# A change to a kernel

A Trainium2 kernel in Tile. Each change is traced through the code before it is run; then its result is given, and at the end why.

## The inputs

From the reference program:

~~~python
D_MODEL = 1024
BATCH = 1
SEQ = 256
DEPTH = 2
N_A_LAYERS = (DEPTH + 1) // 2
N_B_LAYERS = DEPTH - N_A_LAYERS
HEAD_DIM = 64
MEM_HEADS = 4
MEM_WIDTH = MEM_HEADS * HEAD_DIM
PRIMARY_WIDTH = D_MODEL - MEM_WIDTH
B_HEADS = PRIMARY_WIDTH // HEAD_DIM
CONV_CH = PRIMARY_WIDTH
CONV_WIDTH = 31
D_FF = 256 * ((8 * D_MODEL // 3 + 255) // 256)
MOBA_BLOCK = 256
MOBA_TOPK = 3
Q_CHUNK = 16
ROPE_THETA = 500000.0
ROPE_DIM = HEAD_DIM // 4
EPS = 1e-6
kernel_name = 'conformer_conv_moba_yoco_hybrid'
_drawn_inputs = setup_inputs
def setup_inputs(seed: int = 0) -> dict:
    key = jax.random.key(seed)
    it = iter(jax.random.split(key, 64))
    def w(shape, fan_in):
        return jax.random.normal(next(it), shape, jnp.float32) * fan_in ** -0.5
    def gain(shape):
        return 1.0 + 0.01 * jax.random.normal(next(it), shape, jnp.float32)
    def bias(shape):
        return 0.01 * jax.random.normal(next(it), shape, jnp.float32)
    x = jax.random.normal(next(it), (BATCH, SEQ, D_MODEL), jnp.float32)
    mem = jax.random.normal(next(it), (BATCH, 256, D_MODEL), jnp.float32)
    offsets = jax.random.randint(next(it), (BATCH, 1), 0, 8192, dtype=jnp.int32)
    positions = (offsets + jnp.arange(SEQ, dtype=jnp.int32)[None, :]).astype(jnp.int32)
    return {
        'x': x, 'mem': mem, 'positions': positions,
        'ffn1_norm_g': gain((DEPTH, D_MODEL)),
        'ffn1_w_gate': w((DEPTH, D_MODEL, D_FF), D_MODEL),
        'ffn1_w_up': w((DEPTH, D_MODEL, D_FF), D_MODEL),
        'ffn1_w_down': w((DEPTH, D_FF, D_MODEL), D_FF),
        'mix_norm_g': gain((DEPTH, D_MODEL)),
        'mem_norm_g': gain((DEPTH, D_MODEL)),
        'w_mem_kv': w((DEPTH, D_MODEL, 2 * MEM_WIDTH), D_MODEL),
        'mem_q_norm_g': gain((DEPTH, HEAD_DIM)),
        'mem_k_norm_g': gain((DEPTH, HEAD_DIM)),
        'w_o': w((DEPTH, PRIMARY_WIDTH + MEM_WIDTH, D_MODEL), PRIMARY_WIDTH + MEM_WIDTH),
        'ffn2_norm_g': gain((DEPTH, D_MODEL)),
        'ffn2_w_gate': w((DEPTH, D_MODEL, D_FF), D_MODEL),
        'ffn2_w_up': w((DEPTH, D_MODEL, D_FF), D_MODEL),
        'ffn2_w_down': w((DEPTH, D_FF, D_MODEL), D_FF),
        'a_w_in': w((N_A_LAYERS, D_MODEL, 2 * CONV_CH + MEM_WIDTH), D_MODEL),
        'a_dw_kernel': w((N_A_LAYERS, CONV_WIDTH, 1, CONV_CH), CONV_WIDTH),
        'a_dw_bias': bias((N_A_LAYERS, CONV_CH)),
        'a_ln_g': gain((N_A_LAYERS, CONV_CH)),
        'a_ln_b': bias((N_A_LAYERS, CONV_CH)),
        'kv_norm_g': gain((D_MODEL,)),
        'w_kv': w((D_MODEL, 2 * PRIMARY_WIDTH), D_MODEL),
        'k_norm_g': gain((HEAD_DIM,)),
        'b_w_in': w((N_B_LAYERS, D_MODEL, PRIMARY_WIDTH + MEM_WIDTH), D_MODEL),
        'b_q_norm_g': gain((N_B_LAYERS, HEAD_DIM)),
    }
def setup_inputs(seed=0):
    import zlib
    import numpy as np
    out = dict(_drawn_inputs(seed))
    spreads = {}
    factors = {'ffn1_norm_g': 8.0,
     'mix_norm_g': 8.0,
     'mem_norm_g': 8.0,
     'mem_q_norm_g': 8.0,
     'mem_k_norm_g': 8.0,
     'ffn2_norm_g': 8.0,
     'a_dw_bias': 35.936,
     'a_ln_g': 64.0,
     'a_ln_b': 64.0,
     'kv_norm_g': 34.272,
     'k_norm_g': 35.813,
     'b_q_norm_g': 38.359}
    for name, (base, spread) in spreads.items():
        noise = np.random.default_rng([zlib.crc32(name.encode()), seed]).standard_normal(out[name].shape)
        drawn = base * np.exp(spread * noise) if base else spread * noise
        out[name] = __import__('jax').numpy.asarray(drawn.astype(out[name].dtype))
    for name, factor in factors.items():
        out[name] = (out[name] * factor).astype(out[name].dtype)
    return out
~~~

## The kernel

This version passes the check below. Parts that the changes do not touch are left out, as marked.

~~~python
from contextlib import ExitStack
import numpy as np
import concourse.bass as bass
import concourse.tile as tile
from concourse import mybir
from concourse._compat import with_exitstack
F32 = mybir.dt.float32
F32R = mybir.dt.float32r
BF16 = mybir.dt.bfloat16
I32 = mybir.dt.int32
AF = mybir.ActivationFunctionType
ALU = mybir.AluOpType
AX = mybir.AxisListType
P = 128
DM = 1024
KD = DM // P
SEQ = 256
NT = SEQ // P
DFF = 2816
KF = DFF // P
HD = 64
MEM_HEADS = 4
MW = MEM_HEADS * HD
PW = DM - MW
BH = PW // HD
NPAIR = BH // 2
CC = PW // P
TAPS = 31
PAD = TAPS - 1
ROT = 16
HALF = ROT // 2
EPS = 1e-6
SCALE = HD ** -0.5
CH = 2048
HC = 1024
# ... lines 36 to 41 stand in the diff
BLOCK = P - PAD
BLOCKS = (SEQ + BLOCK - 1) // BLOCK
WINDOWS = ((0, 0), (0, 1), (1, 1), (1, 2))
D_SPEC = 0
D_FWD = HC
D_INV = D_FWD + len(WINDOWS) * P
ND = D_INV + BLOCK
TERMS = 3 * 32
MEM_AT = 9
WIDE = HC + 64
TOKEN_AT = {**dict.fromkeys((*range(9, 11), *range(36, 44), *range(81, 87), *range(120, 124)), 40),
            35: 16}
MIX1 = """
# ... lines 55 to 65 stand in the diff
a5.lo x0.10 x1.10 e0.x e0.h e0.l e0.q x0.11 e2.x e2.q x1.11 lo15 e1.x e0.a hi16 lo16 x2.10 hi17 e3.x x3.11 lo17 e4.x
e2.a e1.h e1.l e3.q e3.a e3.h e3.l e2.h e1.q e1.a e2.l e4.q e4.h e4.a x3.10 e7.x e7.q e7.a e4.l e6.x e6.q e6.h x2.11
e5.x e5.h e5.q e6.l e6.a e5.a e5.l e7.h e7.l hi18 hi19 lo18 lo19
""".split()
AHEAD = 3
EARLY = 3
X_PIECES = [slice(0, 1), slice(1, 2), slice(2, 3), slice(3, 4), slice(4, 6), slice(6, 8)]
QUARTERS = [slice(i * CH // 4, (i + 1) * CH // 4) for i in range(4)]
HALVES = [slice(0, HC), slice(HC, CH)]
W_PIECES = [[slice(0, CH // 8), slice(CH // 8, CH // 4), *QUARTERS[1:]], HALVES, HALVES]
def x_columns(tiles):
    return slice(KD + tiles.start * SEQ if tiles.start else 0, KD + tiles.stop * SEQ)
ON_POOL = (("a1", 1), ("a3", 0), ("a3", 1), ("a4", 0), ("a4", 1), ("m0", 0))
ON_VECTOR = (("a0", 0), ("a1", 0), ("a3", 1), ("a4", 0), ("a5", 1), ("m0", 1))
OUT_KS = (6, 7, 0, 1, 2, 3, 4, 5)
INV_FREQ = [float.fromhex(h) for h in (
    "0x1.0000000000000p+0", "0x1.8d27600000000p-3", "0x1.3411900000000p-5", "0x1.ddee9e0000000p-8",
    "0x1.72ba420000000p-10", "0x1.1f91f00000000p-12", "0x1.be21880000000p-15", "0x1.5a0f4e0000000p-17")]
TWO_PI = 6.283185307179586
PI_1 = 6.28125
PI_2 = 0.0019340515136718750
PI_3 = TWO_PI - PI_1 - PI_2
ROUND = 12582912.0
V_FFN1, V_MIX, V_MEM, V_FFN2, V_KV = 0, 16, 32, 48, 64
V_CB = 72
V_LG = V_CB + CC
V_LB = V_LG + CC
V_QG = V_LB + CC
NV = V_QG + 2
G_MQ, G_MK, G_K, G_Q = 0, 1, 3, 4
NG = 5
C_ID, C_MASK, C_FREQ = 0, P, 2 * P
NCONST = 2 * P + HALF
@with_exitstack
def tile_kernel(ctx: ExitStack, tc: tile.TileContext, w, xT, memT, pos, vec, hg, const, spec, out):
    nc = tc.nc
    cp = ctx.enter_context(tc.tile_pool(name="cp", bufs=1))
# ... lines 103 to 109 left out
    cst = cp.tile([P, NCONST], F32, name="cst")
# ... lines 111 to 118 left out
    ident = cst[:, C_ID:C_ID + P]
# ... lines 120 to 122 left out
    for i in range(WARM):
        nc.tensor.matmul(pw[:, :2 * P], busy, busy[:, None, :].to_broadcast([P, 2, P]), start=True, stop=True)
# ... lines 125 to 127 left out
    state = {"chunk": 0, "half": 0, "raw": None, "order": "", "last": {}, "between": None, "made": [], "opens": None}
# ... lines 129 to 171 left out
    dve, act, gps = Ordered(nc.vector, "V"), Ordered(nc.scalar, "A"), Ordered(nc.gpsimd, "G")
    def A(i):
        return in_order("A", i)
    def V(i):
        return in_order("V", i)
# ... lines 177 to 184 left out
    def mmul(*a, **k):
        return in_order("P", nc.tensor.matmul(*a, **k))
    def transp(*a, **k):
        i = in_order("P", nc.tensor.transpose(*a, **k))
# ... lines 189 to 201 left out
    def half_hi():
# ... lines 203 to 206 left out
        at = slice(TOKEN_AT.get(n, 0), TOKEN_AT.get(n, 0) + HC)
        wh = wp.tile([P, WIDE], F32R, name=f"wh{n}_{h}", tag="wh", bufs=4)[:, at]
        wl = wp.tile([P, WIDE], F32R, name=f"wl{n}_{h}", tag="wl", bufs=4)[:, at]
# ... lines 210 to 212 left out
        def hi(s):
            state["act"] = act.activation(wh[:, s], raw[:, s], AF.Copy)
            return state["act"]
        def lo(s):
# ... lines 217 to 221 left out
        return wh, wl, parts, hi, lo
    def make(n):
        for _ in range(n):
            wh, wl, parts, hi, lo = half_hi()
            for s in parts:
                hi(s)
                lo(s)
# ... lines 229 to 244 left out
    def mm3(o, wt, y, k, first, last, **kw):
        h, l = wt
        i = mmul(o, h, by_turns(y[:, k, 0]), start=first, stop=False, **kw)
        mmul(o, h, by_turns(y[:, k, 1]), start=False, stop=False, **kw)
        mmul(o, l, by_turns(y[:, k, 0]), start=False, stop=last, **kw)
        return i
    def mm2(o, wt, y, k, first, last, turn=None):
        h, l = wt
        a = mmul(o, h, y[:, k].rearrange("p a (b s) -> p a s b", b=2), start=first, stop=False)
# ... lines 254 to 257 left out
        b = mmul(o[:, :SEQ], l, by_turns(y[:, k, 0]), start=False, stop=last)
# ... lines 259 to 263 left out
    def both_halves(name, o, tag):
# ... lines 265 to 267 left out
        dve.tensor_tensor(rows2(a), spread(o[:, :SEQ]), rows2(c), op=ALU.add)
        return a
    def mm3_tok(o, wh, wl, y, t, k, c, first, last):
        s = slice(t * P, (t + 1) * P)
        mmul(o, y[:, k, 0, s], by_turns(wh[:, c]), start=first, stop=False)
        mmul(o, y[:, k, 0, s], by_turns(wl[:, c]), start=False, stop=False)
        mmul(o, y[:, k, 1, s], by_turns(wh[:, c]), start=False, stop=last)
# ... lines 275 to 287 left out
    def square_sum(name, acc, src, first, adder=gps):
        if first:
            act.activation(acc, src, AF.Square)
        else:
            sq = tp.tile([P, SEQ], F32, name=name, tag="sq")
            act.activation(sq, src, AF.Square)
            adder.tensor_tensor(acc, acc, sq, op=ALU.add)
    def mean_cols(name, acc):
        pr = psum(name + "p", "aux", 2)
        for i in range(NT):
            mmul(pr[:, i:i + 1], acc[:, i * P:(i + 1) * P], onec, start=True, stop=True)
        v = tp.tile([P, NT], F32, name=name + "v", tag="rv")
        state["stat"] = dve.tensor_scalar(v, pr[:, :NT], EPS, None, op0=ALU.add)
# ... lines 301 to 310 left out
    def bcast_rows(name, r):
        pb = psum(name + "p", "aux", 2)
        for i in range(NT):
            transp(pb[:, i * P:(i + 1) * P], r[:, i:i + 1].to_broadcast([P, P]), ident)
# ... lines 315 to 320 left out
    def ffn(name, y, acc, nexts, store=False, quick=False, hook=None, after=None, hook_down=None, r=None, plan=None,
# ... lines 322 to 328 left out
        rb = None if r is None else bcast_rows(name + "nb", r)
# ... lines 330 to 333 left out
        def rows():
            norm["rb"] = bcast_rows(name + "nb", norm["r"])
# ... lines 336 to 354 left out
        for j in range(KF):
# ... lines 356 to 359 left out
            if first and j == 0:
# ... lines 361 to 366 left out
                behind(nc.scalar.dma_start(cst, const), state["act"])
                behind(nc.scalar.dma_start(vt[:, :V_CB], vec[:, :V_CB]), state["act"])
                sq = cp.tile([P, KD, SEQ], F32, name="sq0", tag="kv")
# ... lines 370 to 374 left out
                while n > 1:
                    n //= 2
                    add = dve.tensor_tensor(acc if n == 1 else sq[:, :n].rearrange("p k s -> p (k s)"),
                                                  sq[:, :n].rearrange("p k s -> p (k s)"),
                                                  sq[:, n:2 * n].rearrange("p k s -> p (k s)"), op=ALU.add)
                    if n == KD // 2:
                        behind(add, state["dve"])
# ... lines 382 to 385 left out
            else:
                at = ("sc", 2) if first and j == 2 else ()
                pg, pu = psum(f"{name}g{j}", *at), psum(f"{name}u{j}", *at)
# ... lines 389 to 423 left out
        for m in range(KD):
# ... lines 425 to 434 left out
            if store:
                dve.tensor_tensor(rows2(x[:, m]), spread(po[:, :SEQ]), rows2(x[:, m]), op=ALU.add)
                if both_sums:
                    c = tp.tile([P, SEQ], F32, name=f"{name}d{m}c", tag="cvq")
                    act.activation(rows2(c), spread(po[:, SEQ:]), AF.Copy)
                    dve.tensor_tensor(x[:, m], x[:, m], c, op=ALU.add)
# ... lines 441 to 448 left out
            dve.tensor_tensor(x[:, m], d, x[:, m], op=ALU.add)
# ... lines 450 to 457 left out
    def heads_norm(name, t, n):
# ... lines 459 to 461 left out
        dve.tensor_reduce(ms[:, :n], sq[:, :n * HD].rearrange("p (h d) -> p h d", d=HD), axis=AX.X, op=ALU.add)
        return ms
    def rope(name, q, cos, sin, a=None, b=None, on=lambda i: i):
# ... lines 465 to 468 left out
        def heads(table):
            return table[:, :, None, :].to_broadcast([P, n, h, table.shape[2]])
# ... lines 471 to 473 left out
        on(dve.tensor_tensor(q[:, :, :, :ROT], a, b, op=ALU.add))
    def gain_b(g, n):
        return gt[:, None, g * HD:(g + 1) * HD].to_broadcast([P, n, HD])
    def to_heads_T(name, src, dst, pair0, t, tag="aux", scale=1.0):
        pp = psum(name, tag, 2)
        for i in range(2):
            transp(pp[:, i * P:(i + 1) * P], src[:, i * P:(i + 1) * P], ident)
# ... lines 481 to 495 left out
    def keys(name, r, g, dst, pair0, rot, defer=None, gq=None, tag="aux"):
# ... lines 497 to 503 left out
        def normed(t, tt):
            ms = heads_norm(f"{name}s{t}", tt, 4)
            v = tp.tile([P, 4], F32, name=f"{name}v{t}", tag="hv")
            dve.tensor_scalar(v, ms, 1.0 / HD, EPS, op0=ALU.mult, op1=ALU.add)
# ... lines 508 to 510 left out
            dve.tensor_tensor(t3, t3, rk[:, :, None].to_broadcast([P, 4, HD]), op=ALU.mult)
            gps.tensor_tensor(t3, t3, gain_b(g, 4), op=ALU.mult)
            if rot:
                rope(f"{name}o{t}", t3[:, None], cosT[:, t:t + 1], sinT[:, t:t + 1])
# ... lines 515 to 518 left out
            else:
                defer.append(turn)
        use.taken_out, use.normed = taken_out, normed
        return use
    def values(name, r, dst, col0):
        def use(t, o):
            act.activation(dst[:, t, col0:col0 + MW], o, AF.Copy, scale=r[:, t:t + 1])
        return use
    def attend_pair(name, qT, kT, v, vcol0, pair, causal, tag, done, pr, pT, o_tag=("mm", 4), pp_tag="aux"):
        hs = [slice(e * HD, (e + 1) * HD) for e in range(2)]
        S = [psum(f"{name}s{e}", tag, 2) for e in range(2)]
        spans = ((0, P), (P, 3 * P)) if causal else ((0, SEQ), (SEQ, 2 * SEQ))
        width = spans[1][1]
        opened = []
        for t, (lo, hi) in enumerate(spans):
            for e in range(2):
                i = mmul(S[e][:, lo:hi], qT[hs[e], pair, t * P:(t + 1) * P], kT[hs[e], pair, :hi - lo],
                         start=t == 0 or not causal, stop=not causal, skip_group_check=causal)
# ... lines 537 to 546 stand in the diff
            if causal:
                for t, (lo, hi) in enumerate(spans):
                    in_order("V", dve.tensor_reduce(nb[e][:, t:t + 1], S[e][:, lo:hi], axis=AX.X, op=ALU.min))
            else:
                in_order("V", dve.tensor_reduce(nb[e], S[e].rearrange("p (t k) -> p t k", t=NT), axis=AX.X,
                                                      op=ALU.min))
        yield
        sm = [tp.tile([P, NT], F32, name=f"{name}u{e}", tag="sm", bufs=4) for e in range(2)]
        for e in range(2):
            for t, (lo, hi) in enumerate(spans):
                state["func"] = in_order("A", act.activation(
                    pr[e][:, lo:hi], S[e][:, lo:hi], AF.Exp, bias=nb[e][:, t:t + 1], scale=-1.0,
                    accum_out=sm[e][:, t:t + 1]))
        yield
        for e in range(2):
            rs = tp.tile([P, NT], F32, name=f"{name}rs{e}", tag="rs", bufs=4)
            in_order("V", dve.reciprocal(rs, sm[e]))
            for t, (lo, hi) in enumerate(spans):
                in_order("V", dve.tensor_scalar(pr[e][:, lo:hi], pr[e][:, lo:hi], rs[:, t:t + 1], None,
# ... lines 566 to 568 left out
        if causal:
# ... lines 570 to 572 left out
        for e in range(2):
            for src, dst in blocks:
                transp(pp[e][:, dst:dst + P], pr[e][:, src:src + P], ident)
        yield
        in_order("A", act.activation(pT[0][:, :width], pp[0][:, :width], AF.Copy))
        if causal:
            in_order("A", act.activation(pT[1][:, :width], pp[1][:, :width], AF.Copy))
        else:
            in_order("V", dve.tensor_copy(pT[1][:, :width], pp[1][:, :width]))
# ... lines 582 to 584 left out
        for e in range(2):
            mmul(o[hs[e], :SEQ], v[:, 0, vc[e]], pT[e][:, :SEQ], start=True, stop=False)
        for e in range(2):
            if causal:
                mmul(o[hs[e], P:SEQ], v[:, 1, vc[e]], pT[e][:, SEQ:SEQ + P], start=False, stop=True)
            else:
                mmul(o[hs[e], :SEQ], v[:, 1, vc[e]], pT[e][:, SEQ:], start=False, stop=True)
# ... lines 592 to 595 left out
        for _ in range(n):
# ... lines 597 to 620 left out
    def out_end(m, o, ys, acc, g, name):
        dve.tensor_tensor(x[:, m], o, x[:, m], op=ALU.add)
# ... lines 623 to 626 left out
    for k in range(KD):
        h, l = scaled_split(y, x[:, k], k, None, k % 2 == 0)
        if k == 0:
            state["opens"] = l
            wh, wl, parts, hi, lo = half_hi()
            for s in W_PIECES[0][:2]:
                hi(s)
            lo(parts[0])
        elif k == 1:
            behind(h, state["act"])
            behind(l, state["dve"])
            state["lead"] = state["act"]
            hi(parts[1])
            lo(parts[1])
            state["made"].append((wh, wl))
    kv0 = []
    def prepare(j):
        if j == MEM_AT:
# ... lines 645 to 652 stand in the diff
                dve.memset(vt[r:r + ROT, V_QG + 1:V_QG + 2], -1.0)
        if j == 13:
            pm = psum("cbm", "aux", 2)
            mmul(pm[:, :CC], onem, vt[:, V_CB:V_CB + CC], start=True, stop=True)
            total = tp.tile([P, 1], F32, name="cbt", tag="cbt", bufs=1)
            dve.tensor_reduce(total, pm[:, :CC], axis=AX.X, op=ALU.add)
            dve.tensor_scalar(cb, vt[:, V_CB:V_CB + CC], total, None, op0=ALU.subtract)
            raw = dft[0][:, D_FWD:D_INV]
            act.activation(fwd[:, 0], raw, AF.Copy)
            dve.tensor_tensor(fwd[:, 1], raw, fwd[:, 0].bitcast(F32), op=ALU.subtract)
        if j == 14:
            posf = cp.tile([P, NT], F32, name="posf")
            dve.tensor_copy(posf, pt)
            ang = cp.tile([P, NT, HALF], F32, name="ang")
            for i in range(NT):
                dve.tensor_scalar(ang[:, i], cst[:, C_FREQ:C_FREQ + HALF], posf[:, i:i + 1], None, op0=ALU.mult)
            for shift, dst in ((0.25, cosT), (0.0, sinT)):
                kk = tp.tile([P, NT, HALF], F32, name="kk", tag="kk")
                dve.tensor_scalar(kk, ang, 1.0 / TWO_PI, shift, op0=ALU.mult, op1=ALU.add)
                dve.tensor_scalar(kk, kk, ROUND, ROUND, op0=ALU.add, op1=ALU.subtract)
                rr = tp.tile([P, NT, HALF], F32, name="rr", tag="rr")
                dve.scalar_tensor_tensor(rr, kk, -PI_1, ang, op0=ALU.mult, op1=ALU.add)
                dve.scalar_tensor_tensor(rr, kk, -PI_2, rr, op0=ALU.mult, op1=ALU.add)
                dve.scalar_tensor_tensor(rr, kk, -PI_3, rr, op0=ALU.mult, op1=ALU.add)
                if shift:
                    dve.tensor_scalar(rr, rr, TWO_PI / 4, None, op0=ALU.add)
# ... lines 679 to 682 left out
                else:
                    dve.tensor_scalar(dst[:, :, :HALF], dst[:, :, HALF:], -1.0, None, op0=ALU.mult)
            g = gt[:, G_Q * HD:G_Q * HD + ROT]
            dve.tensor_tensor(cosQ, cosT, g[:, None].to_broadcast([P, NT, ROT]), op=ALU.mult)
            for to, fr in ((slice(0, HALF), slice(HALF, ROT)), (slice(HALF, ROT), slice(0, HALF))):
                dve.tensor_tensor(sinQ[:, :, to], sinT[:, :, to], g[:, None, fr].to_broadcast([P, NT, HALF]),
                                        op=ALU.mult)
        if j == 5:
            nc.sync.dma_start(vt[:, V_CB:], vec[:, V_CB:])
            nc.sync.dma_start(pt, pos)
            nc.sync.dma_start(gt, hg)
            nc.sync.dma_start(mT, memT)
            dft.append(cp.tile([P, ND], F32, name="dft", tag="kv"))
            nc.sync.dma_start(dft[0], spec)
        if j != 8:
            return
        macc = tp.tile([P, SEQ], F32, name="macc", tag="macc", bufs=1)
# ... lines 700 to 707 stand in the diff
    sinQ = cp.tile([P, NT, ROT], F32, name="sinQ")
    rm = cp.tile([P, NT], F32, name="rm")
    dft = []
    cb = cp.tile([P, CC], F32, name="cb")
    fwd = cp.tile([P, 2, len(WINDOWS) * P], F32R, name="fwd")
    my1 = []
    def memory1(m):
        if not my1:
            my1.append(y_tiles("my1"))
        mem_prep(1, my1[0], (m,))
    (y,), acc = ffn("a", y, None, (V_MIX,), quick=True, hook=prepare, after=AF.Exp, hook_down=memory1,
                    plan={(3, "g", 0): "mean", (3, "u", 0): "rows"})
    hc = cp.tile([P, KF * 2 * SEQ], F32, name="hc", tag="hs")
    taken = [0]
    def place(*shape):
        n = int(np.prod(shape))
        taken[0] += n
# ... lines 725 to 753 left out
    def spectrum(wc):
        pa, pb, pc = psum("spa", "sc", 2), psum("spb", "sc", 2), psum("spc", "aux", 2)
        for i, o in enumerate((pa, pb)):
            mmul(o, wc[:TERMS, i * P:(i + 1) * P], wc[:TERMS, 2 * P:2 * P + GROUP], start=True, stop=True)
            mmul(pc[:, i * REST:(i + 1) * REST], wc[:TERMS, i * P:(i + 1) * P], wc[:TERMS, 2 * P + GROUP:], start=True,
# ... lines 759 to 776 left out
    def parts(t, hl, cols):
        hi, lo = hl
        n = cols.stop - cols.start
        s = slice(t * n, (t + 1) * n)
        act.activation(hi[:, s], tok[:, t, cols], AF.Copy)
        dve.tensor_tensor(lo[:, s], tok[:, t, cols], hi[:, s].bitcast(F32), op=ALU.subtract)
    def forward(hl, cols, outs):
        n = cols.stop - cols.start
        hi, lo = hl
        for b in range(BLOCKS):
            mine = [(i, t) for i, (t, bb) in enumerate(WINDOWS) if bb == b]
            for j, (i, t) in enumerate(mine):
                s, f = slice(t * n, (t + 1) * n), slice(i * P, (i + 1) * P)
                mmul(outs[b], fwd[:, 0, f], by_turns(hi[:, s]), start=j == 0, stop=False)
                mmul(outs[b], fwd[:, 0, f], by_turns(lo[:, s]), start=False, stop=False)
                mmul(outs[b], fwd[:, 1, f], by_turns(hi[:, s]), start=False, stop=j == len(mine) - 1)
# ... lines 793 to 801 left out
    def joined(cols, b):
        dve.scalar_tensor_tensor(prod[:, b, cols], prod[:, b, cols], 1.0, swap[:, b, cols], op0=ALU.mult, op1=ALU.add,
# ... lines 804 to 809 left out
    def center():
        dve.tensor_tensor(sums[:, 0], sums[:, 0], sums[:, 1], op=ALU.add)
        dve.tensor_scalar(sums[:, 0], sums[:, 0], -1.0 / PW, None, op0=ALU.mult)
    def centered(b):
        if b == 1:
            act.activation(prod[:, b], prod[:, b], AF.Identity, bias=sums[:, 0, b:b + 1])
        else:
            dve.tensor_scalar(prod[:, b], prod[:, b], sums[:, 0, b:b + 1], None, op0=ALU.add)
    def inverse(c, o):
        for b in range(BLOCKS):
            n = min(BLOCK, SEQ - b * BLOCK)
            mmul(o[:, b * BLOCK:b * BLOCK + n], prod[:, b, c * P:(c + 1) * P], inv[:, :n], start=True, stop=True)
        act.activation(sqs[:, c], o, AF.Square, bias=bias[c])
    def keep_cv(c, o):
        dve.tensor_scalar(cv[:, c], o, bias[c], None, op0=ALU.add)
# ... lines 825 to 842 left out
        for _ in range(n):
            next(head, None)
    def queries0(t):
        o = mq[t][:, :MW]
# ... lines 847 to 851 left out
        dve.tensor_scalar(v_, ms, rr["e"][:, t:t + 1], None, op0=ALU.add)
        c = tp.tile([P, 4], F32, name=f"mq0c{t}", tag="hr")
        gps.tensor_tensor(c, v_, mhalf[:, :4], op=ALU.pow)
        def scaled():
            dve.tensor_tensor(q3, q3, c[:, :, None].to_broadcast([P, 4, HD]), op=ALU.mult)
# ... lines 857 to 863 left out
    mq = [psum(f"mq0{t}") for t in range(NT)]
    head = columns("mq0", mq, MW)
# ... lines 866 to 876 left out
    for scaled, _ in q2:
# ... lines 878 to 882 left out
    for _, turn in q2:
# ... lines 884 to 900 left out
    for _ in range(2):
# ... lines 902 to 923 left out
    pr = [psum(f"cr{t}") for t in range(NT)]
    head = columns("cr", pr)
# ... lines 926 to 934 left out
    for t in range(NT):
        gate(t, pr[t][:, REST:], rest)
        glu(t, pr[t][:, :REST], rest)
# ... lines 938 to 955 left out
    whd, wld, whole, hi, lo = half_hi()
    hi(whole[0])
# ... lines 958 to 960 left out
    lo(whole[0])
# ... lines 962 to 965 left out
    def variance(c, first, last):
        for i in range(NT):
            mmul(pv[:, i:i + 1], sqs[:, c, i * P:(i + 1) * P], onel, start=first and i == 0, stop=last,
                 skip_group_check=True)
    for c in range(CC):
# ... lines 971 to 975 left out
        if 1 <= c < 3:
            gps.tensor_tensor(sqs[:, 0], sqs[:, 0], sqs[:, c], op=ALU.add)
    dve.tensor_tensor(sqs[:, CC - 2], sqs[:, CC - 2], sqs[:, CC - 1], op=ALU.add)
# ... lines 979 to 985 left out
    dve.tensor_scalar(vc, pv[:, :NT], EPS, None, op0=ALU.add)
# ... lines 987 to 991 left out
    for i in range(NT):
        transp(rlb[:, i * P:(i + 1) * P], rl[:, i:i + 1].to_broadcast([P, P]), ident)
# ... lines 994 to 1036 left out
    squares = cp.tile([P, KD, SEQ], F32, name="osq", tag="t8k")
    def out_y(m):
        scaled_split(ys, x[:, m], m, V_FFN2)
        act.activation(squares[:, m], x[:, m], AF.Square)
    def out_x(m, po):
        o = rows2(both_halves(f"oad{m}", po, "g")) if m < KD - 1 else spread(po[:, :SEQ])
        dve.tensor_tensor(rows2(x[:, m]), o, rows2(x[:, m]), op=ALU.add)
        if m == KD - 1:
            out_y(m - 1)
            wh, wl, (whole,), _, lo = ends[0]
            lo(whole)
# ... lines 1048 to 1072 left out
    def sum_squares():
        n = KD
        while n > 1:
            n //= 2
            dve.tensor_tensor(acc if n == 1 else squares[:, :n].rearrange("p k s -> p (k s)"),
                              squares[:, :n].rearrange("p k s -> p (k s)"),
                              squares[:, n:2 * n].rearrange("p k s -> p (k s)"), op=ALU.add)
# ... lines 1080 to 1092 left out
    (y,), acc = ffn("c", y, acc, (V_MIX + KD,), after=AF.Exp, r=rkv,
# ... lines 1094 to 1108 left out
    def step(name):
        def add(f):
            steps[name] = f
        return add
# ... lines 1113 to 1115 left out
    for i in range(20):
        @step(f"hi{i}")
        def _(i=i):
            halves[i] = half_hi()
            for s in halves[i][2]:
                j = A(halves[i][3](s))
            if i == 4:
                behind(j, state["ends"][0])
            if i >= 16:
                state["made"].append(halves[i][:2])
        @step(f"lo{i}")
        def _(i=i):
            for s in halves[i][2]:
                j = V(halves[i][4](s))
            if i == 3:
                behind(j, state["ends"][1])
    eps = place(NT)
    @step("rq")
    def _():
        steps["rq_sum"] = psum("rqp", "aux", 2)
        for t in range(NT):
            mmul(steps["rq_sum"][:, t:t + 1], acc[:, t * P:(t + 1) * P], onec, start=True, stop=True)
    @step("re")
    def _():
        V(dve.tensor_scalar(eps, steps["rq_sum"][:, :NT], EPS, HD * EPS, op0=ALU.add, op1=ALU.mult))
    def queries1(name, u, units, turned):
# ... lines 1142 to 1144 left out
        at = {}
        for j in range(4):
            for t in range(NT):
                @step(f"{name}.{j}{t}")
                def _(j=j, t=t):
                    if j == 0:
                        at[t] = psum(f"{name}J{t}")
                    wh, wl = halves[4 * u + j][:2]
                    for i in range(2):
                        k = 2 * j + i
                        mm3_tok(at[t], wh, wl, y, t, k, slice(i * 2 * MW, (i + 1) * 2 * MW), k == 0, k == KD - 1)
        for t in range(NT):
            def o3(t):
                return at[t].rearrange("p (h d) -> p h d", d=HD)
            @step(f"{name}.sq{t}")
            def _(t=t):
                A(act.activation(sq[:, t], o3(t), AF.Square))
            @step(f"{name}.rd{t}")
            def _(t=t):
                V(dve.tensor_reduce(ms[:, t], sq[:, t], axis=AX.X, op=ALU.add))
                V(dve.tensor_scalar(ms[:, t], ms[:, t], eps[:, t:t + 1], None, op0=ALU.add))
            @step(f"{name}.pw{t}")
            def _(t=t):
                G(gps.tensor_tensor(c[:, t], ms[:, t], mhalf[:, :n], op=ALU.pow))
            @step(f"{name}.sc{t}")
            def _(t=t):
                V(dve.tensor_tensor(q[:, t], o3(t), c[:, t, :, None].to_broadcast([P, n, HD]), op=ALU.mult))
        own = q[:, :, turned]
        ra, rb_ = (place(NT, own.shape[2], ROT) for _ in range(2))
        @step(f"{name}.rope")
        def _():
            rope(name, own, cosQ, sinQ, ra, rb_, V)
        for h0, (unit, pair0) in zip((0, 4), units):
            @step(f"{unit}.T")
            def _(unit=unit, h0=h0):
                at[unit] = psum(f"{unit}T", "aux", 2)
                for i in range(2):
                    for t in range(NT):
                        transp(at[unit][:, (i * NT + t) * P:(i * NT + t + 1) * P],
                               q[:, t, h0 + 2 * i:h0 + 2 * i + 2].rearrange("p h d -> p (h d)"), ident)
            @step(f"{unit}.ev")
            def _(unit=unit, pair0=pair0):
# ... lines 1187 to 1192 stand in the diff
        vc = [slice(pair * P + e * HD, pair * P + (e + 1) * HD) for e in range(2)]
        spans = ((0, P), (P, 3 * P)) if causal else ((0, SEQ), (SEQ, 2 * SEQ))
        width = spans[1][1]
        nb, sm, rs = ([place(NT) for _ in range(2)] for _ in range(3))
        pr = prs[p % 2]
        at = {}
        @step(f"{name}.S")
        def _():
            S = at["S"] = [psum(f"{name}s{e}", *(("mm", 4) if p % 2 else ("sc", 2))) for e in range(2)]
            opened = []
# ... lines 1203 to 1232 stand in the diff
                for t, (lo, hi) in enumerate(spans):
                    keep(on.tensor_scalar(pr[e][:, lo:hi], pr[e][:, lo:hi], rs[e][:, t:t + 1], None, op0=ALU.mult))
            @step(f"{name}.rc{e}")
            def _(e=e):
                V(dve.reciprocal(rs[e], sm[e]))
            @step(f"{name}.nm{e}")
            def _(e=e):
                if (name, e) in ON_POOL:
                    divide(e, gps, lambda i: i)
                else:
                    divide(e, dve, lambda i: i)
            @step(f"{name}.tr{e}")
            def _(e=e):
                at[e] = psum(f"{name}pp{e}", "aux", 2)
                if causal:
                    blocks = ((0, 0), (P, P), (2 * P, 2 * P))
                else:
                    blocks = ((0, 0), (P, 2 * P), (2 * P, P), (3 * P, 3 * P))
                for a, b in blocks:
                    transp(at[e][:, b:b + P], pr[e][:, a:a + P], ident)
            @step(f"{name}.ev{e}")
            def _(e=e):
                if (name, e) not in ON_VECTOR:
                    A(act.activation(pTs[e][:, :width], at[e][:, :width], AF.Copy))
                else:
                    V(dve.tensor_copy(pTs[e][:, :width], at[e][:, :width]))
        @step(f"{name}.o")
        def _():
            o = at["o"] = psum(f"{name}o", *(("aux", 2) if kc in (CC - 2, CC - 1) else ()))
            for e in range(2):
                mmul(o[hs[e], :SEQ], v[:, 0, vc[e]], pTs[e][:, :SEQ], start=True, stop=False)
            for e in range(2):
                if causal:
                    mmul(o[hs[e], P:SEQ], v[:, 1, vc[e]], pTs[e][:, SEQ:SEQ + P], start=False, stop=True)
                else:
                    mmul(o[hs[e], :SEQ], v[:, 1, vc[e]], pTs[e][:, SEQ:], start=False, stop=True)
        @step(f"{name}.hi")
        def _():
            A(act.activation(cat[:, kc, 0], at["o"][:, :SEQ], AF.Copy))
        @step(f"{name}.lo")
        def _():
            V(dve.tensor_tensor(cat[:, kc, 1], at["o"][:, :SEQ], cat[:, kc, 0].bitcast(F32), op=ALU.subtract))
    @step("tab")
    def _():
        A(act.activation(warm, onec, AF.Silu))
    sums = new_acc("obacc")
    squares = place(KD, SEQ)
    seen = []
    def output(mp):
        at = {}
        def product(h, i):
            wh, wl = halves[8 + 4 * h + mp][:2]
            for j, k in enumerate(OUT_KS[4 * h:4 * h + 4]):
                s = slice((i * 4 + j) * P, (i * 4 + j + 1) * P)
                opens = h == 0 and j == 0
                first = mm3(at["o"][:, i * SEQ:(i + 1) * SEQ], (wh[:, s], wl[:, s]), cat, k, opens and i == 0,
                            h == 1 and j == 3, skip_group_check=True)
                if opens and i == 0:
                    at["first"] = first
                elif opens:
                    behind(first, at["first"])
        @step(f"x{mp}.0")
        def _():
            at["o"] = psum(f"obo{mp}")
            for i in range(2):
                product(0, i)
        for i in range(2):
            m = 2 * mp + i
            @step(f"x{mp}.1{i}")
            def _(i=i):
                product(1, i)
            @step(f"e{m}.x")
            def _(m=m, i=i):
                V(dve.tensor_tensor(rows2(x[:, m]), spread(at["o"][:, i * SEQ:(i + 1) * SEQ]), rows2(x[:, m]), op=ALU.add))
            gm = vt[:, V_FFN2 + KD + m:V_FFN2 + KD + m + 1]
            @step(f"e{m}.h")
            def _(m=m, gm=gm):
                A(act.activation(ys[:, m, 0], x[:, m], AF.Copy, scale=gm))
            @step(f"e{m}.l")
            def _(m=m, gm=gm):
                V(dve.scalar_tensor_tensor(ys[:, m, 1], x[:, m], gm, ys[:, m, 0].bitcast(F32), op0=ALU.mult,
                                                 op1=ALU.subtract))
            @step(f"e{m}.q")
            def _(m=m):
                A(act.activation(squares[:, m], x[:, m], AF.Square))
            @step(f"e{m}.a")
            def _(m=m):
                seen.append(m)
                if len(seen) > 1:
                    G(gps.tensor_tensor(sums, squares[:, seen[0]] if len(seen) == 2 else sums, squares[:, m],
                                              op=ALU.add))
    kT, v = kv1
    queries1("p", 0, (("mq", NPAIR), ("b0", 0)), slice(4, 8))
    queries1("r", 1, (("b1", 2), ("b2", 4)), slice(0, 8))
# ... lines 1327 to 1339 left out
def _pack_weights(np_, d):
# ... lines 1341 to 1346 left out
    def pair(m0, m1, n):
        a, b = a_tiles(m0, KD, n), a_tiles(m1, KD, n)
        chunks(np_.stack([a, b], axis=2))
# ... lines 1350 to 1358 left out
    def ffn_kv(which, layer, memory):
        pair(d[f"{which}_w_gate"][layer], d[f"{which}_w_up"][layer], KF)
        if memory:
# ... lines 1362 to 1364 left out
            parts.append(np_.concatenate([up[:MEM_AT], kv, up[MEM_AT:]], axis=0))
# ... lines 1366 to 1368 left out
    parts[0] = np_.concatenate([head.transpose(1, 0, 2), parts[0][2:]], axis=0)
# ... lines 1370 to 1373 left out
    cols(np_.concatenate([w_in[:, GROUP:PW], w_in[:, PW + GROUP:2 * PW]], axis=1))
# ... lines 1375 to 1380 left out
    cols(np_.concatenate([b_in[:, PW:], b_in[:, :PW]], axis=1))
    out_pairs(d["w_o"][1])
    ffn_kv("ffn2", 1, False)
    packed = np_.ascontiguousarray(np_.concatenate(parts, axis=0))
# ... lines 1385 to 1389 left out
def _pack_vectors(np_, d):
    def c(v):
        return v.reshape(-1, P).T
# ... lines 1393 to 1397 left out
    parts.append(np_.tile(np_.stack([d["mem_q_norm_g"][1], d["b_q_norm_g"][0]], axis=1), (2, 1)))
    return np_.ascontiguousarray(np_.concatenate(parts, axis=1))
def _spectral(np_, d):
    f = np_.arange(FREQS)
    def rows(n):
        a = 2 * np_.pi / P * f[:, None] * n[None, :]
        t = np_.concatenate([np_.cos(a), -np_.sin(a)], axis=0)
# ... lines 1405 to 1408 left out
    real = np_.concatenate([c[:FREQS], c[FREQS:FREQS + 1], c[1:FREQS]], axis=0)
    imag = np_.concatenate([-c[FREQS:], c[FREQS:]], axis=0)
    imag[0] = imag[FREQS] = 0.0
    for i in range(3):
        r = slice(32 * i, 32 * i + TAPS)
        out[r, :P], out[r, P:2 * P] = real.T, imag.T
        out[r, 2 * P:HC] = d["a_dw_kernel"][0, :, 0, :]
    whole = rows(np_.arange(P))
    for i, (t, b) in enumerate(WINDOWS):
        n = t * P + np_.arange(P) - (b * BLOCK - PAD)
        inside = (n >= 0) & (n < P)
        out[inside, D_FWD + i * P:D_FWD + (i + 1) * P] = whole[:, n[inside]].T
# ... lines 1421 to 1424 left out
def _constants(np_):
# ... lines 1426 to 1428 left out
    c[:, C_MASK:C_MASK + P] = np_.where(k <= q, 0.0, MASKED)
    c[:, C_FREQ:] = np_.asarray(INV_FREQ, np_.float32)[None, :]
    return c
def kernel(**inputs):
# ... lines 1433 to 1435 left out
    def tr(a):
        return np.ascontiguousarray(a[0].T.reshape(KD, P, SEQ).transpose(1, 0, 2))
    hg = np.concatenate([d["mem_q_norm_g"][0], d["mem_k_norm_g"][0], d["mem_k_norm_g"][1],
                         d["k_norm_g"], d["b_q_norm_g"][0]])
    arrays = {
        "w": _pack_weights(np, d),
        "xT": _in_pieces(np, np.concatenate([d["ffn1_norm_g"][0].reshape(KD, P).T, tr(d["x"]).reshape(P, KD * SEQ)],
                                            axis=1), [x_columns(s) for s in X_PIECES]),
        "memT": tr(d["mem"]),
        "pos": np.ascontiguousarray(d["positions"].reshape(NT, P).T),
# ... lines 1446 to 1458 left out
    return np.ascontiguousarray(got.reshape(DM, SEQ).T)[None]
~~~

## The check

Each version is built for the chip and then run in the instruction-level simulator with its race detector on. The run must end, and the outputs must be finite and agree with the reference within bounds. A version can fail by a data race, a semaphore race, a deadlock, NaN or inf, wrong values, a read of memory that it has not written, or a refusal by the build. The simulator fills memory that was never written with NaN and refuses most reads of bytes that still belong to an earlier tile. Tile gives a tile its slot at its first write; tiles of one tag take their slots in the order in which the code first writes them, while other ready work may be reordered; a deadlock over slots is found when the kernel is built. The race detector takes semaphore waits and drains, with what follows from them, as order. Queue order serves between TensorE's matmuls and transposes, except in the row-tile case below; on another engine it does not order a compute instruction's write after an earlier compute instruction's read, whatever the distance. It also counts as data races, when nothing orders them, two engines on one PSUM bank and 32-partition quadrant, reads included; two matmuls from different row tiles of one tiling mode into one bank and quadrant; and two Pool instructions in which different Q7 cores both read or both write the same 16 partitions, the cores being counted from each operand's start partition. A wait on an engine's compute instruction covers its earlier compute instructions. Most reads of SBUF or PSUM bytes last written under another tensor's name are refused, padding included.

## Change 1, to the kernel above

~~~diff
--- before.py
+++ after.py
@@ -36,6 +36,7 @@
 NB = 2 * MW
 WARM = 13
 MASKED = 1e30
+FAR = 3e38
 GROUP = 512
 REST = PW - GROUP
 FREQS = P // 2
@@ -55,11 +56,11 @@
 hi0 lo0 p.00 hi1 lo1 hi2 hi3 p.01 lo2 lo3 p.11 p.21 p.31 rq re hi4 p.10 p.20 p.sq1 p.rd1 p.pw1 hi5 lo4 lo5 p.sc1 p.30
 p.sq0 p.rd0 hi6 lo6 hi7 r.00 r.01 r.11 p.pw0 hi8 r.21 lo7 p.sc0 mq.T r.31 p.rope b0.T lo8 mq.ev m0.S r.sq1 r.rd1
 m0.mn0 m1.S m1.mn0 m0.mn1 b0.ev m1.mn1 m0.ex0 m1.ex0 m0.rc0 r.10 m1.rc0 m1.nm0 r.20 r.30 m1.ex1 r.pw1 m0.nm0 r.sc1
-m1.tr0 m1.rc1 m1.nm1 m1.tr1 m0.ex1 r.sq0 a1.S m0.rc1 a1.K m0.nm1 m1.ev0 r.rd0 m1.ev1 a1.mn0 hi9 hi10 a1.mn1 r.pw0
-m0.tr0 m0.ev0 m0.tr1 m0.ev1 r.sc0 r.rope a1.ex0 a1.rc0 a1.nm0 a0.S a1.ex1 a1.rc1 m1.o m1.hi m0.o m0.hi a0.K b1.T
-a0.mn1 b2.T a0.mn0 m1.lo b1.ev a0.ex1 a1.tr0 a0.ex0 b2.ev a1.ev0 a0.rc1 a1.nm1 a3.S a3.K a1.tr1 a1.ev1 a0.nm1 a3.mn0
-a0.rc0 a0.nm0 a3.ex0 a2.S a0.tr1 a0.ev1 a3.mn1 m0.lo a3.ex1 a3.rc0 a3.nm0 a2.K a0.tr0 a2.mn1 a2.ex1 a0.ev0 a5.S a1.o
-a1.hi a0.o a5.K a2.mn0 a2.ex0 a3.rc1 a3.tr0 a3.ev0 a2.rc1 a2.nm1 a2.tr1 a2.ev1 a5.mn0 a2.rc0 a2.nm0 a0.hi a4.S a4.K
+m1.tr0 m1.rc1 m1.nm1 m1.tr1 m0.ex1 r.sq0 a1.S m0.rc1 m0.nm1 m1.ev0 r.rd0 m1.ev1 a1.mn0 hi9 hi10 a1.mn1 r.pw0
+m0.tr0 m0.ev0 m0.tr1 m0.ev1 r.sc0 r.rope a1.ex0 a1.rc0 a1.nm0 a0.S a1.ex1 a1.rc1 m1.o m1.hi m0.o m0.hi b1.T
+a0.mn1 b2.T a0.mn0 m1.lo b1.ev a0.ex1 a1.tr0 a0.ex0 b2.ev a1.ev0 a0.rc1 a1.nm1 a3.S a1.tr1 a1.ev1 a0.nm1 a3.mn0
+a0.rc0 a0.nm0 a3.ex0 a2.S a0.tr1 a0.ev1 a3.mn1 m0.lo a3.ex1 a3.rc0 a3.nm0 a0.tr0 a2.mn1 a2.ex1 a0.ev0 a5.S a1.o
+a1.hi a0.o a2.mn0 a2.ex0 a3.rc1 a3.tr0 a3.ev0 a2.rc1 a2.nm1 a2.tr1 a2.ev1 a5.mn0 a2.rc0 a2.nm0 a0.hi a4.S
 a1.lo a0.lo a5.ex0 a3.nm1 a4.mn1 a5.mn1 hi11 a2.tr0 a2.ev0 a3.tr1 a5.rc0 a3.ev1 x0.0 a3.o a5.ex1 a5.nm0 a4.ex1 lo9
 a2.o a5.rc1 hi12 a5.nm1 a5.tr0 a2.hi a4.rc1 a4.mn0 a4.ex0 lo10 a3.hi a5.tr1 a4.rc0 a5.ev1 a2.lo x1.0 a5.ev0 hi13 lo13
 a4.nm1 a4.tr1 a4.nm0 a4.tr0 a4.ev0 a4.ev1 x2.0 hi14 lo11 a3.lo lo12 tab a5.o a5.hi lo14 a4.o a4.hi a4.lo x3.0 hi15
@@ -537,10 +538,6 @@
                 if t:
                     behind(i, opened[e])
                 opened.append(i)
-        if causal:
-            for e in range(2):
-                mmul(S[e].rearrange("p (a b) -> p a b", b=2 * P)[:, :, :P], identb,
-                     maskb[:, None, :].to_broadcast([P, 2, P]), start=False, stop=True, skip_group_check=True)
         yield
         nb = [tp.tile([P, NT], F32, name=f"{name}n{e}", tag="nb", bufs=4) for e in range(2)]
         for e in range(2):
@@ -645,8 +642,9 @@
             my = mem_prep(0, y_tiles("my0"), range(KD))
             kv0.extend(mem_kv(0, my, rm))
         if j == 12:
-            dve.tensor_copy(identb, ident)
-            dve.tensor_copy(maskb, cst[:, C_MASK:C_MASK + P])
+            dve.memset(masks[:, P:2 * P], 0.0)
+            for at in (0, 2 * P):
+                dve.tensor_copy(masks[:, at:at + P], cst[:, C_MASK:C_MASK + P])
             for gn in (gt[:, G_MQ * HD:(G_MQ + 1) * HD], vt[:, V_QG:V_QG + 2]):
                 dve.tensor_scalar(gn, gn, -1.0, None, op0=ALU.mult)
             for r in (0, HD):
@@ -700,8 +698,7 @@
         for k in range(KD):
             square_sum(f"mq{k}", macc, mT[:, k], k == 0)
         dve.tensor_copy(rm, rstd_cols("rm_", macc))
-    identb = cp.tile([P, P], BF16, name="identb")
-    maskb = cp.tile([P, P], BF16, name="maskb")
+    masks = cp.tile([P, 3 * P], F32, name="masks")
     cosT = cp.tile([P, NT, ROT], F32, name="cosT")
     sinT = cp.tile([P, NT, ROT], F32, name="sinT")
     cosQ = cp.tile([P, NT, ROT], F32, name="cosQ")
@@ -1187,6 +1184,8 @@
                 A(act.activation(qT[:, pair0:pair0 + 2].rearrange("p a s -> p (a s)"), at[unit], AF.Copy))
     prs = [[place(2 * SEQ) for _ in range(2)] for _ in range(2)]
     pTs2 = [[place(2 * SEQ) for _ in range(2)] for _ in range(2)]
+    def masked(e):
+        return squares[:, 2 * e:2 * e + 2].rearrange("p k s -> p (k s)")
     def heads_pair(name, p, qT, kT, v, pair, causal, kc):
         pTs = pTs2[p % 2]
         hs = [slice(e * HD, (e + 1) * HD) for e in range(2)]
@@ -1203,30 +1202,24 @@
             for t, (lo, hi) in enumerate(spans):
                 for e in range(2):
                     i = mmul(S[e][:, lo:hi], qT[hs[e], pair, t * P:(t + 1) * P], kT[hs[e], pair, :hi - lo],
-                             start=t == 0 or not causal, stop=not causal, skip_group_check=causal)
+                             start=True, stop=True)
                     if t:
                         behind(i, opened[e])
                     opened.append(i)
-        if causal:
-            @step(f"{name}.K")
-            def _():
-                S = at["S"]
-                for e in range(2):
-                    mmul(S[e].rearrange("p (a b) -> p a b", b=2 * P)[:, :, :P], identb,
-                         maskb[:, None, :].to_broadcast([P, 2, P]), start=False, stop=True, skip_group_check=True)
         for e in range(2):
             @step(f"{name}.mn{e}")
             def _(e=e):
                 S = at["S"][e]
                 if causal:
                     for t, (lo, hi) in enumerate(spans):
-                        V(dve.tensor_reduce(nb[e][:, t:t + 1], S[:, lo:hi], axis=AX.X, op=ALU.min))
+                        V(dve.tensor_tensor_reduce(masked(e)[:, lo:hi], S[:, lo:hi], masks[:, lo:hi], 1.0, FAR,
+                                                   ALU.add, ALU.min, nb[e][:, t:t + 1]))
                 else:
                     V(dve.tensor_reduce(nb[e], S.rearrange("p (t k) -> p t k", t=NT), axis=AX.X, op=ALU.min))
             @step(f"{name}.ex{e}")
             def _(e=e):
                 for t, (lo, hi) in enumerate(spans):
-                    state["func"] = A(act.activation(pr[e][:, lo:hi], at["S"][e][:, lo:hi], AF.Exp,
+                    state["func"] = A(act.activation(pr[e][:, lo:hi], (masked(e) if causal else at["S"][e])[:, lo:hi], AF.Exp,
                                                            bias=nb[e][:, t:t + 1], scale=-1.0,
                                                            accum_out=sm[e][:, t:t + 1]))
             def divide(e, on, keep):
~~~

### Trace

1. Hunks in the diff's order.
- Constants: `FAR = 3e38` is added.
- `MIX1`: every `aN.K` name is removed and the other names keep their order.
- `attend_pair`: the causal mask matmuls into `S[e]` are removed.
- `prepare(12)`: `identb` and `maskb` are no longer written. `masks` is written instead, zeros in columns 128:256 and the triangle in 0:128 and 256:384.
- Tiles: two bf16 `[P, P]` tiles go. `masks`, `[P, 3*P]` F32 under `cp`, comes.
- `masked(e)`: a new view of `squares[:, 2e:2e+2]`, 512 columns.
- `heads_pair`: the scores matmuls all use `start=True, stop=True`, and the K step goes. The causal `mn` becomes `tensor_tensor_reduce` from PSUM `S` plus `masks` into `masked(e)`, with the minimum in `nb[e]`. The causal `ex` reads `masked(e)`.

2. Space. The bf16 pair took 2 * 256 = 512 bytes per partition and `masks` takes 1536, so growth is 1 KiB. `squares` was already placed. The total cannot be formed from the printed lines.

3. Do the matmuls still leave the right scores? `spans` is (0,128), (128,384). For t=0, `S[e][:, 0:128]` is opened and closed. For t=1, `start=True` on columns 128:384 clears the bank's written bits. The PSUM page says that bits are cleared and data is not, so columns 0:128 stay. Nothing accumulates onto them afterwards, since K is gone. The two heads use separate tiles `S[0]` and `S[1]`, so the row tiles at rows 0 and 64 write different banks. This part holds.

4. Does the mask line up? Span 0 is queries 0..127 against keys 0..127 and adds `masks[:, 0:128]`, the triangle. Span 1 is queries 128..255 against keys 0..255. Its columns 128:256 add the zeros and 256:384 add the triangle. `np_.where(k <= q, 0.0, MASKED)` has the sign for negated scores, and the reduction is a minimum. `FAR` at 3e38 is finite in fp32 and above 1e30, so it is a neutral seed. All three thirds of `masks` are written at j == 12, long before layer 1.

5. Operands of the new instruction. It takes one PSUM input and one SBUF input, which respects the limit of one PSUM tensor for VectorE. It writes fp32 to SBUF. The positional order output, two inputs, scale, scalar, two ops, accumulator is plausible. The Trainium skill does not give this builder's signature, so some doubt about the build stays.

6. Is `squares` the intended object inside `masked`? The name is rebound in `tile_kernel` by `squares = place(KD, SEQ)` before the steps run, because the steps are only registered as closures. The body looks it up at run time and gets the placed region. `mn` writes columns 0:384 before `ex` reads 0:384, so nothing unwritten is read. The later `e{m}.q` writes come after `a4.ex0` and `a4.ex1` in the list, so the sums are not spoiled.

7. `masked(e)` has no dependence on pair or on p % 2. The removed arrangement kept each pair's scores in its own PSUM tile until `ex`. Does any second `mn` for one e come between a pair's `mn` and `ex`? Run by hand for e = 0: `a1.mn0`, `a1.ex0`, `a0.mn0`, `a0.ex0`, `a3.mn0`, `a3.ex0`, `a2.mn0`, `a2.ex0`, `a5.mn0`, `a5.ex0`, `a4.mn0`, `a4.ex0`. Each is consumed before the next write. That side is clean.

8. For e = 1: `a1.mn1`, `a1.ex1`, `a0.mn1`, `a0.ex1`, `a3.mn1`, `a3.ex1`, `a2.mn1`, `a2.ex1`. Clean so far. Then the line reads "a5.ex0 a3.nm1 a4.mn1 a5.mn1 hi11", and after it "a3.o a5.ex1 a5.nm0 a4.ex1". So `a4.mn1` fills `masked(1)` with pair a4's scores, and `a5.mn1` overwrites the same 384 columns. `a5.ex1` reads its own scores, then `a4.ex1` reads a5's scores with a4's `nb[1]` as bias.

9. Could Tile's tracking rescue this? It keeps program order between accesses: `a5.mn1` after `a4.mn1`, and both reads after `a5.mn1`. The access is therefore ordered but holds the wrong contents, so no race arises from it. The loop that executes `MIX1` is left out; the names are taken as run in listed order, since the list's whole role is to be that order.

10. What value results? `a4.ex1` computes exp(s5 - max4) with s5 of one head and max4 of another. The input gains are large: `k_norm_g` is scaled by 35.813 and `b_q_norm_g` by 38.359. After head norms and the 1/8 scale, q has length about 38 and k about 8 * 35.8 = 286, so a score between unrelated directions has a spread of about 38 * 286 / 8, near 1370. Row 0 of span 0 has one key, and early rows few, so s5 - max4 exceeds 88 on a large share of rows. fp32 exp overflows there and gives +inf.

11. Following it on: `accum_out=sm[e]` becomes inf, `dve.reciprocal(rs[e], sm[e])` gives 0, and `a4.nm1` multiplies inf by 0, which is NaN. The transpose and `a4.o` carry it into `cat`, then the output product spreads it. Rows where s5 - max4 is far below zero give a sum of 0, reciprocal inf, and again 0 * inf = NaN. So the fault shows as non-finite values and not just as a mismatch.

12. Remaining places. In `attend_pair` the causal branch loses its mask, but that matters only to a causal caller; the calls are left out, and the layer 0 use appears to be the memory one. Uses of `identb` or `maskb` in left-out lines cannot be checked. Removing K takes away writes to `S` only, and Tile regenerates the waits. Sharing `masked(e)` adds WAR waits from `mn` on the earlier `ex`; in the listed order these point backwards, so no cycle follows.

13. Weighing. The clobbered `masked(1)` between `a4.mn1` and `a4.ex1` is certain on every schedule. With these gains it overflows or underflows whole rows, so inf and then NaN is the expected first failure. Finite wrong values would need mild scores, and a build refusal of the new instruction is the lesser alternative.

Verdict before the run: it produces NaN or inf (chance of passing: 4 in 100).

### Result

The version produced NaN or inf.

~~~text
NonfiniteError: dt.float32@room_7302_set+4610:[[11264, 128], [1, 128]]_acted has 331 nonfinite elements, 2.020263671875%
~~~

## Trying a fix

Step 8 found it: `a5.mn1` overwrites `masked(1)` before `a4.ex1`. The 11264 is `room`'s row, `KF * 2 * SEQ`. The 331 nonfinite elements are 2.02% of 128 by 128, span 0 of an `Exp`; offset 4610 is likely `masked(1)`. Each `p % 2` needs its own region.

~~~diff
--- before.py
+++ after.py
@@ -1185,6 +1185,7 @@
     prs = [[place(2 * SEQ) for _ in range(2)] for _ in range(2)]
     pTs2 = [[place(2 * SEQ) for _ in range(2)] for _ in range(2)]
-    def masked(e):
-        return squares[:, 2 * e:2 * e + 2].rearrange("p k s -> p (k s)")
+    def masked(e, turn):
+        k = 4 * turn + 2 * e
+        return squares[:, k:k + 2].rearrange("p k s -> p (k s)")
     def heads_pair(name, p, qT, kT, v, pair, causal, kc):
         pTs = pTs2[p % 2]
@@ -1213,5 +1214,5 @@
                 if causal:
                     for t, (lo, hi) in enumerate(spans):
-                        V(dve.tensor_tensor_reduce(masked(e)[:, lo:hi], S[:, lo:hi], masks[:, lo:hi], 1.0, FAR,
+                        V(dve.tensor_tensor_reduce(masked(e, p % 2)[:, lo:hi], S[:, lo:hi], masks[:, lo:hi], 1.0, FAR,
                                                    ALU.add, ALU.min, nb[e][:, t:t + 1]))
                 else:
@@ -1220,5 +1221,5 @@
             def _(e=e):
                 for t, (lo, hi) in enumerate(spans):
-                    state["func"] = A(act.activation(pr[e][:, lo:hi], (masked(e) if causal else at["S"][e])[:, lo:hi], AF.Exp,
+                    state["func"] = A(act.activation(pr[e][:, lo:hi], (masked(e, p % 2) if causal else at["S"][e])[:, lo:hi], AF.Exp,
                                                            bias=nb[e][:, t:t + 1], scale=-1.0,
                                                            accum_out=sm[e][:, t:t + 1]))
~~~

Four views of two slots fill the eight of `squares` exactly, so no space is added, and every `e{m}.q` stays behind the last `Exp`. The calls that set `p` are left out, but `a4.ex1` writes its `pr` before `a5.nm1` reads a5's, so the passing kernel needs a4 and a5 on different parities. Each parity then runs `mn` and `ex` in turn. A wait or a mismatch that the NaN hid remains the smaller risk. Chance of passing: 87 in 100.

The patched version passed the check.

The run confirms that one region per `p % 2` and head cures the fault, with the change kept and no order added; it was not run on a chip. It gives up only free slots 4 to 7 of `squares` during attention. Offset 4610 as `masked(1)` and the parities of a4 and a5 rested on left-out lines; the pass supports the parities. `attend_pair` still lacks its mask, which a causal caller would need.

## Why change 1 failed

The rule comes from the code: a scratch shared by pairs must be consumed before the next pair fills it. Tile orders the accesses but cannot restore contents. Before the change the list had the same `a4.mn1`, `a5.mn1`, `a5.ex1`, `a4.ex1` order, and each pair's own PSUM tiles `at["S"]` kept the scores. A chip would compute from the same overwritten scores, so the harm is real.

The trace in hindsight. Step 8 decided it, by running the list for e = 1; step 7 rightly cleared e = 0.

Recounted: 1536 - 512 = 1024 bytes; 38.359 * 8 * 35.813 / 8 is about 1374, near the trace's 1370. Step 10's "a large share of rows" is not confirmed, since the message gives elements and no row count. The stop comes at an activation, so the NaN chain of step 11 was not shown.

The first run settles step 5's doubt: the build took `tensor_tensor_reduce`. The patched version's pass also bears out the mask alignment and seed of step 4. Step 9 rested on the left-out loop that runs `MIX1`, and step 12 on left-out calls of `attend_pair`.

To carry over. When a change moves per-pair scores from their own PSUM tiles to a scratch indexed only by head, list each write and its last read in the hand-written step order for each index, and look for a second write before that read.
